# Transformer block with spatial gating, top-k attention and squared-ReLU feed-forward

A Trainium2 kernel in Tile, and a series of changes to it. Each change is traced through the code, then its result is given.

The kernel runs one block on 1024 tokens of width 1024: modulated projections, spatial gating, attention over selected keys, an output projection, and a feed-forward of width 4096. For most products TensorE multiplies float32r operands split into a high and a low part, three matmuls per product into PSUM; ScalarE and VectorE evacuate and split, GpSimd shares the elementwise work, and DMAs from the sync and scalar queues move weights and scratch rows. The feed-forward works on 16 pairs of 128-wide tiles with seven block products instead of eight for most pairs; its activations go through `f_dram`, except for the last pair, which stays in `FL`. The second multiplication takes the pairs in groups, accumulates them into `CC` and `XX`, finishes one more pair separately, normalises each row block and adds the residual. Tile orders all of this by the accesses to each tile, and each tag's `bufs` bounds how many of its tiles are live.

## The inputs

The reference program's inputs, by name, type and shape:

~~~text
x: float32 [1, 1024, 1024]
c: float32 [1, 1024]
positions: int32 [1, 1024]
w_ada: float32 [1, 1024, 6144]
b_ada: float32 [1, 6144]
g_pre_mix: float32 [1, 1024]
w_in: float32 [1, 1024, 2376]
g_sgu_v: float32 [1, 512]
w_spatial: float32 [1, 4, 128, 128]
b_spatial: float32 [1, 4, 128]
g_out_sgu: float32 [1, 512]
g_out_attn: float32 [1, 512]
w_out: float32 [1, 1024, 1024]
g_post_mix: float32 [1, 1024]
g_pre_ffn: float32 [1, 1024]
w_ff1: float32 [1, 1024, 4096]
w_ff2: float32 [1, 4096, 1024]
g_post_ffn: float32 [1, 1024]
~~~

## The kernel

This version passes the check below. Parts that the changes do not touch are left out, as marked.

~~~python
import math
from contextlib import ExitStack
import concourse.bass as bass
import concourse.tile as tile
from concourse import mybir
from concourse._compat import with_exitstack
from concourse.masks import make_identity
F32 = mybir.dt.float32
F32R = mybir.dt.float32r
BF = mybir.dt.bfloat16
I32 = mybir.dt.int32
AF = mybir.ActivationFunctionType
OP = mybir.AluOpType
PSUM = bass.MemoryType.PSUM
P = 128
S = 1024
D = 1024
NB = 8
KD = 8
DFF = 4096
EPS = 1e-6
TOPK = 256
NEG = -3.0e38
BIG = float(2.0 ** 100)
SGN = -2147483648
INV_FREQ = [float.fromhex(h) for h in (
    "0x1.0000000000000p+0", "0x1.8d275e0000000p-3", "0x1.3411900000000p-5", "0x1.ddee9c0000000p-8",
    "0x1.72ba440000000p-10", "0x1.1f91f00000000p-12", "0x1.be21880000000p-15", "0x1.5a0f4e0000000p-17")]
C_U, C_V, C_Q, C_K, C_VAL, C_QI, C_KI = 0, 512, 1024, 1536, 1664, 1792, 2304
@with_exitstack
def trunk(ctx, tc, x, c, positions, w_ada, b_ada, g_pre_mix, w_in, g_sgu_v, w_spatial, b_spatial,
          g_out_sgu, g_out_attn, w_out, g_post_mix, g_pre_ffn, w_ff1, w_ff2, g_post_ffn, out, dbg=None):
    nc = tc.nc
    V, A, G, T = nc.vector, nc.scalar, nc.gpsimd, nc.tensor
# ... lines 35 to 38 left out
    def nm(s):
        uid[0] += 1
        return f"{s}_{uid[0]}"
    def bcast_rows(src, n, parts=P):
        return bass.AP(tensor=src.tensor, offset=src.offset, ap=[[0, parts], [1, n]])
    def rows(src, r0, n):
        return bass.AP(tensor=src.tensor, offset=src.offset + r0 * P, ap=[[P, n], [1, P]])
    cst = ctx.enter_context(tc.tile_pool(name="cst", bufs=1))
    hm = ctx.enter_context(tc.tile_pool(name="hm", bufs=2))
    wp = ctx.enter_context(tc.tile_pool(name="wp", bufs=12))
    rp = ctx.enter_context(tc.tile_pool(name="rp", bufs=2))
    ps = ctx.enter_context(tc.tile_pool(name="ps", bufs=2, space=PSUM))
    def p_mm():
        return ps.tile([P, 512], F32, tag="mm", name=nm("mm"))
    def p_tr():
        return ps.tile([P, 512], F32, tag="tr", name=nm("tr"), bufs=3)
    def p_lg():
        return ps.tile([P, 512], F32, tag="lg", name=nm("lg"), bufs=3)
    def ct(shape, dt, name):
        return cst.tile(shape, dt, tag=name, name=name)
    def push(name, side="left"):
        st = ExitStack()
        return st, st.enter_context(tc.tile_pool(name=name, bufs=1, side=side, reuse_waits="tile"))
    def stage(n):
        tc.cur_priority = n * 100000
    def after(ins, prev):
        if prev is not None:
            tc.add_manual_dep(ins.ins, prev.ins.name,
                              mybir.DependencyInfo(mybir.DependencyClass.NoSync, mybir.DependencyReason.DATA),
                              reason="one activation table at a time")
# ... lines 69 to 74 left out
    V.memset(mhalf, -0.5)
    def rstd_of(dst, ss, n):
        w = ss.shape[-1]
        V.tensor_scalar(dst, ss, 1.0 / n, EPS, op0=OP.mult, op1=OP.add)
        G.tensor_tensor(dst, dst, mhalf[:, :w], op=OP.pow)
    mid_stack, mid = push("mid")
    KS = mid.tile([P, 2, S], F32R, name="KS")
    VV = mid.tile([P, NB, 2, 64], F32, name="VV")
    boff = [P * (b * (b + 1) // 2) for b in range(NB)]
    soff = {b: boff[b] - boff[2] for b in range(2, NB)}
    o0_dram = nc.dram_tensor("o0_scratch", [S, 512], F32, kind="Internal").ap()
    ya_dram = nc.dram_tensor("ya_scratch", [S, 512], F32, kind="Internal").ap()
    b_stack, bp = push("bp", "right")
    BI = bp.tile([P, P * 36], BF, name="BI")
    k_stack, kp = push("kp", "right")
    KI = kp.tile([P, S], F32R, name="KI")
    t0_stack, t0 = push("t0")
    crow = t0.tile([8, P], F32, name="crow")
    nc.scalar.dma_start(crow, rows(c, 0, 8))
    NR = 92
    rtile = t0.tile([NR, P], F32, name="rtile")
    posr = t0.tile([8, P], I32, name="posr")
    XT = {}
    def load_x(j):
        XT[j] = wp.tile([P, D], F32, tag="w", name=nm("x"))
        nc.sync.dma_start(XT[j], x2d[j * P:(j + 1) * P, :])
    ADB = [hm.tile([P, KD, 1024], F32, tag="hm", name=nm("ada")) for _ in range(2)]
    def load_ada(g, ks):
        for k in ks:
            nc.sync.dma_start(ADB[k // 4][:, 2 * (k % 4) + g], w_ada[k * P:(k + 1) * P, g * 1024:(g + 1) * 1024])
# ... lines 105 to 124 left out
    posf = t0.tile([8, P], F32, name="posf")
# ... lines 126 to 128 left out
    ang = t0.tile([P, 8, 8], F32, name="ang")
    for f in range(8):
        V.tensor_scalar(ang[:, :, f], pp[:, :8], INV_FREQ[f], None, op0=OP.mult)
    CS = ct([P, 2, 8, 16], F32, "CS")
    MAGIC = 1.5 * 2.0 ** 23
    c1, c2 = 6.28125, 2029.0 / 2.0 ** 20
    c3 = 2 * math.pi - c1 - c2
    for i, (turn, add) in enumerate(((0.25, math.pi / 2), (0.0, 0.0))):
        n_ = t0.tile([P, 64], F32, name=nm("n"))
# ... lines 138 to 141 left out
        r_ = t0.tile([P, 64], F32, name=nm("r"))
# ... lines 143 to 151 left out
    accs = [t0.tile([P, 1024], F32, tag="adacc", name=nm("adacc"), bufs=2) for _ in range(2)]
# ... lines 153 to 159 left out
    def ada_cols(dst, accs):
        p = p_mm()
        n = 0
        for acc in accs:
            for e in range(acc.shape[-1] // P):
                T.matmul(p[:, n:n + 1], acc[:, e * P:(e + 1) * P], ones, start=True, stop=True)
                n += 1
        V.tensor_copy(dst, p[:, :n])
# ... lines 168 to 175 left out
    def load_w(src, k0, parts, scale=None, nk=2, vec=False, tile_of=None):
        n = sum(q[2] for q in parts)
        r = rp.tile([P, nk, 512], F32, tag="raw", name=nm("raw"))
        for at, col, w in parts:
            nc.sync.dma_start(r[:, :, at:at + w],
                              src[k0 * P:(k0 + nk) * P, col:col + w].rearrange("(k p) n -> p k n", p=P))
        res = []
        for i in range(nk):
            t = tile_of(k0 + i) if tile_of else wp.tile([P, 2, 512], F32R, tag="w", name=nm("w"))
            split_w(t[:, 0, :n], t[:, 1, :n], r[:, i, :n], None if scale is None else scale[:, k0 + i:k0 + i + 1], vec)
            res.append(t)
        return res
    def split_w(hi, lo, r, scale, vec=False):
        if scale is None:
            if vec:
                V.tensor_copy(hi, r)
            else:
                A.activation(hi, r, AF.Copy)
            G.tensor_tensor(lo, r, hi.bitcast(F32), op=OP.subtract)
        else:
            A.activation(hi, r, AF.Copy, scale=scale)
            V.scalar_tensor_tensor(lo, r, scale, hi.bitcast(F32), op0=OP.mult, op1=OP.subtract)
    def w_chunk(src, parts, scale=None, vec=False, tile_of=None):
        res = []
        for k0 in range(0, KD, 2):
            res += load_w(src, k0, parts, scale, vec=vec, tile_of=tile_of)
        return res
    xT = [t0.tile([P, KD, 512], F32, tag="xT", name=nm("xT"), bufs=2) for _ in range(2)]
    hT = [hm.tile([P, 2, KD, 512], F32R, tag="hm", name=nm("hT")) for _ in range(2)]
    ssx = ct([P, 8], F32, "ssx")
    rsx = ct([P, 8], F32, "rsx")
    def pre_norm(j):
# ... lines 208 to 210 left out
        jk = t0.tile([P, 1024], BF, tag="jk", name=nm("jk"), bufs=1)
# ... lines 212 to 227 left out
    def modulate(hh):
        for k in range(KD):
            g, sh = G1[:, k:k + 1], SH1[:, k:k + 1]
            f = t0.tile([P, 512], F32, tag="hf", name=nm("hf"), bufs=2)
            V.tensor_scalar(f, xT[hh][:, k], g, sh, op0=OP.mult, op1=OP.add)
            hi = hT[hh][:, 0, k]
            A.activation(hi, xT[hh][:, k], AF.Identity, scale=g, bias=sh)
            (G if k % 4 == 3 else V).tensor_tensor(hT[hh][:, 1, k], f, hi.bitcast(F32), op=OP.subtract)
    def proj(p, j, wt, n):
        h, t = hT[j // 4], (j % 4) * P
        for k in range(KD):
            lh, ll = h[:, 0, k, t:t + P], h[:, 1, k, t:t + P]
            T.matmul(p[:, :n], lh, wt[k][:, 0, :n], start=k == 0, stop=False)
            T.matmul(p[:, :n], lh, wt[k][:, 1, :n], start=False, stop=False)
            T.matmul(p[:, :n], ll, wt[k][:, 0, :n], start=False, stop=k == KD - 1)
    def rope(t, j, nh, pool):
        q = t.rearrange("p (h e) -> p h e", h=nh)[:, :, 0:16]
        a = pool.tile([P, 8, 16], F32, tag="ropea", name=nm("ra"), bufs=1)[:, :nh]
        b = pool.tile([P, 8, 16], F32, tag="ropeb", name=nm("rb"), bufs=1)[:, :nh]
        cb = CS[:, 0, j, None, :].to_broadcast([P, nh, 16])
        sb = CS[:, 1, j, None, :].to_broadcast([P, nh, 16])
        G.tensor_tensor(a, q, cb, op=OP.mult)
        G.tensor_tensor(b, q, sb, op=OP.mult)
        G.tensor_tensor(q[:, :, 0:8], a[:, :, 0:8], b[:, :, 8:16], op=OP.subtract)
        G.tensor_tensor(q[:, :, 8:16], a[:, :, 8:16], b[:, :, 0:8], op=OP.add)
    def dup_T(p, t, heads):
        for i, h in enumerate(heads):
            T.transpose(p[:, i * P:(i + 1) * P], t[:, h].rearrange("p w e -> p (w e)"), ident)
    WI = ct([P, NB, 8], F32, "WI")
# ... lines 257 to 261 left out
    for j in range(NB):
# ... lines 263 to 266 left out
        kv = t0.tile([P, 3, 2, 64], F32, tag="kv", name=nm("kv"), bufs=2)
# ... lines 268 to 280 left out
    def q_stack(pool, q, grp, qs):
        qd = pool.tile([P, 4, 2, 64], F32, tag="qd", name=nm("qd"), bufs=1)
        qv = q[:, grp * 256:grp * 256 + 256].rearrange("p (h e) -> p h e", h=4)
        G.tensor_copy(qd, qv[:, :, None, :].to_broadcast([P, 4, 2, 64]))
        pt = p_tr()
        dup_T(pt, qd, range(4))
        A.activation(qs[:, 0], pt, AF.Copy)
        V.tensor_tensor(qs[:, 1], pt, qs[:, 0].bitcast(F32), op=OP.subtract)
        return qs
    def chunks(n):
        m = -(-n // 512)
        return [(i * (n // m), n // m) for i in range(m)]
    t0_stack.close()
    sc_stack, scp = push("scp")
    SC = scp.tile([P, P * 33], F32, name="SC")
    u_stack, up = push("up")
    gvb = up.tile([P, 512], F32, name="gvb")
    nc.sync.dma_start(gvb, bcast_rows(g_sgu_v, 512))
    wsp = wp.tile([P, 4, P], F32, tag="w", name="wsp")
# ... lines 300 to 302 left out
    WM = up.tile([P, 4, P], F32, name="WM")
# ... lines 304 to 315 left out
    QI = {}
    IB = (7, 6, 5, 4, 3, 2)
    def qi_proj(b):
        p = p_mm()
        proj(p, b, wC0, 512)
        QI[b] = ip.tile([P, 512], F32, tag="qi", name=nm("qi"), bufs=3)
        A.activation(QI[b], p, AF.Copy)
        rope(QI[b], b, 8, kp)
    def index(b):
# ... lines 325 to 327 left out
        for grp in range(2):
            qs = q_stack(ip, QI[b], grp, ip.tile([P, 2, 512], F32R, tag="qs", name=nm("qs"), bufs=2))
            for h4 in range(4):
                h = grp * 4 + h4
                r = ip.tile([P, 1024], F32, tag="relu", name=nm("relu"), bufs=2)
# ... lines 333 to 343 left out
    for i, b in enumerate(IB):
        if i == 0:
            qi_proj(IB[0])
            qi_proj(IB[1])
            qi_proj(IB[2])
        elif i + 2 < len(IB):
            qi_proj(IB[i + 2])
        index(b)
    i_stack.close()
    k_stack.close()
    q_st, qp = push("qp", "right")
    p2_stack, p2 = push("p2", "right")
    mod2 = ct([P, 32], F32, "mod2")
    def ada_sum(g):
        acc = wp.tile([P, 1024], F32, tag="w", name=nm("adacc"))
        for k in range(KD):
            t = wp.tile([P, 1024], F32, tag="w", name=nm("ada"))
            nc.sync.dma_start(t, w_ada[k * P:(k + 1) * P, g * 1024:g * 1024 + 1024])
            if k == 0:
                V.tensor_scalar(acc, t, cact[:, 0:1], None, op0=OP.mult)
            else:
                V.scalar_tensor_tensor(acc, t, cact[:, k:k + 1], acc, op0=OP.mult, op1=OP.add)
        return acc
    G2 = ct([P, 8], F32, "G2")
    SH2 = ct([P, 8], F32, "SH2")
    gate = ct([P, 2, 8], F32, "gate")
    ADA = {}
    def ada_use(g):
        m = mod2[:, (g - 2) * 8:(g - 2) * 8 + 8]
        ada_cols(m, (ADA[g],))
        if g == 3:
            V.tensor_tensor(SH2, m, cols[:, 32:40], op=OP.add)
        elif g == 4:
            V.scalar_tensor_tensor(G2, m, 1.0, cols[:, 40:48], op0=OP.add, op1=OP.add)
            V.tensor_tensor(G2, G2, cols[:, 56:64], op=OP.mult)
        else:
            i, b0, g0 = (0, 24, 76) if g == 2 else (1, 48, 84)
            V.tensor_tensor(gate[:, i], m, cols[:, b0:b0 + 8], op=OP.add)
            V.tensor_tensor(gate[:, i], gate[:, i], cols[:, g0:g0 + 8], op=OP.mult)
    def gate_rows(dst, i):
        for hh in range(2):
            p = p_tr()
            for k in range(4):
                T.matmul(p[:, k * P:(k + 1) * P], gate[:, i, hh * 4 + k:hh * 4 + k + 1].to_broadcast([P, P]), ident,
                         start=True, stop=True)
            A.activation(dst[:, hh * 512:hh * 512 + 512], p, AF.Copy)
    stage(4)
    ssv = ct([P, NB, 4], F32, "ssv")
    ssa = ct([P, NB, 2], F32, "ssa")
    def gating(cc, j, p):
        uv = up.tile([P, 512], F32, tag="uv", name=nm("uv"), bufs=2)
        ge = A.activation(uv, p, AF.Gelu_apprx_tanh)
        vn = up.tile([P, 2, P], F32, tag="vn", name=nm("vn"), bufs=2)
        ss = ssv[:, j, 2 * cc:2 * cc + 2]
        for i in range(2):
            v = uv[:, 256 + i * P:256 + (i + 1) * P]
            V.tensor_tensor_reduce(vn[:, i], v, v, scale=1.0, scalar=0.0, op0=OP.mult, op1=OP.add,
                                   accum_out=ss[:, i:i + 1])
        rstd_of(ss, ss, P)
        G.tensor_tensor(vn.rearrange("p a b -> p (a b)"), uv[:, 256:], gvb[:, cc * 256:cc * 256 + 256], op=OP.mult)
        pg = p_mm()
        ya = up.tile([P, 2, P], F32, tag="ya", name=nm("ya"), bufs=2)
        for i in range(2):
# ... lines 407 to 410 left out
            V.scalar_tensor_tensor(ya[:, i], pg[:, i * P:(i + 1) * P], cols[:, 72 + g:73 + g],
                                   uv[:, i * P:(i + 1) * P], op0=OP.add, op1=OP.mult)
        A.activation(vn.rearrange("p a b -> p (a b)"), ya.rearrange("p a b -> p (a b)"), AF.Square,
                     accum_out=ssa[:, j, cc:cc + 1])
        nc.sync.dma_start(ya_dram[j * P:(j + 1) * P, 256 * cc:256 * cc + 256], ya.rearrange("p a b -> p (a b)"))
        return ge
    pend = []
    for cc in range(2):
        wt = w_chunk(w_in, [(0, C_U + 256 * cc, 256), (256, C_V + 256 * cc, 256)])
        for j in range(NB):
            p = p_mm()
            proj(p, j, wt, 512)
            pend.append((cc, j, p))
            if len(pend) > 1:
                gating(*pend.pop(0))
    last_gelu = gating(*pend.pop(0))
    wQ = w_chunk(w_in, [(0, C_Q, 512)])
    QT = {}
    OB = (0, 1, 7, 6, 5, 4, 3, 2)
    def q_proj(b):
        p = p_mm()
        proj(p, b, wQ, 512)
        QT[b] = qp.tile([P, 512], F32, tag="q", name=nm("q"), bufs=8)
        A.activation(QT[b], p, AF.Copy)
        rope(QT[b], b, 8, qp)
# ... lines 436 to 438 left out
    def junk(b):
        return BI[:, boff[b]:boff[b] + P * (b + 1)]
    groups = [([6, 7], {6}), ([4, 5], {5}), ([2, 3], {3})]
    GT = []
    for gi, (bs, on_act) in enumerate(groups):
        n = len(bs)
        cnt = ct([P, n], F32, f"cnt{gi}")
        sg = ct([P, n], F32, f"sg{gi}")
        kk = ct([P, n], F32, f"kk{gi}")
        kd = ct([P, n], F32, f"kd{gi}")
        th = ct([P, n], I32, f"th{gi}")
        dd = ct([P, n], I32, f"dd{gi}")
        GT.append((cnt, sg, kk, kd, th, dd))
    def score(b):
        return SC[:, soff[b]:soff[b] + P * (b + 1)]
    def count_d(b, thr, dst):
        V.tensor_scalar(junk(b), score(b), thr, None, op0=OP.is_ge, op1=OP.add, accum_out=dst)
    def select(gi):
        bs, on_act = groups[gi]
        cnt, sg, kk, kd, th, dd = GT[gi]
        for i, b in enumerate(bs):
            n = P * (b + 1)
# ... lines 461 to 465 left out
            if b in on_act:
                V.tensor_scalar(kk[:, i:i + 1], kd[:, i:i + 1], 2.0, -n - 1.5, op0=OP.mult, op1=OP.add)
            else:
                V.tensor_copy(kk[:, i:i + 1], kd[:, i:i + 1])
            V.memset(th[:, i:i + 1], (1 << 30) | (SGN if b in on_act else 0))
            V.tensor_scalar(score(b), score(b), sg[:, i:i + 1], None, op0=OP.mult)
        for bit in range(30, -1, -1):
            for i, b in enumerate(bs):
                t = th[:, i:i + 1].bitcast(F32)
                if b in on_act:
                    A.activation(junk(b), score(b), AF.Sign, bias=t, scale=1.0, accum_out=cnt[:, i:i + 1])
                else:
                    count_d(b, t, cnt[:, i:i + 1])
            V.tensor_tensor(dd, cnt, kk, op=OP.is_lt)
            V.scalar_tensor_tensor(th, dd, bit, th, op0=OP.logical_shift_left, op1=OP.bitwise_xor)
            if bit:
                V.tensor_scalar(th, th, 1 << (bit - 1), None, op0=OP.bitwise_or)
        n = len(bs)
        lo = ct([P, n], I32, f"lo{gi}")
        hi = ct([P, n], I32, f"hi{gi}")
        cy = ct([P, n], I32, f"cy{gi}")
        V.tensor_scalar(th, th, 0x7FFFFFFF, None, op0=OP.bitwise_and)
        V.tensor_scalar(lo, th, 0xFFF, None, op0=OP.bitwise_and)
        V.tensor_scalar(hi, th, 12, None, op0=OP.logical_shift_right)
        V.tensor_scalar(cy, lo, 4095, None, op0=OP.is_equal)
        V.tensor_tensor(hi, hi, cy, op=OP.add)
# ... lines 492 to 494 left out
        for i, b in enumerate(bs):
# ... lines 496 to 499 left out
            V.tensor_tensor(dd[:, s], cnt[:, s], kd[:, s], op=OP.is_ge)
            V.copy_predicated(th[:, s], dd[:, s], hi[:, s])
        tf = ct([P, n], F32, f"tf{gi}")
        V.tensor_tensor(tf, th.bitcast(F32), sg, op=OP.mult)
        for i, b in enumerate(bs):
            w = P * (b + 1)
# ... lines 506 to 509 left out
            eq = up.tile([P, 1024], BF, tag="uv", name=nm("eq"), bufs=2)[:, :w]
            V.tensor_scalar(lt, sc, tf[:, s], None, op0=OP.is_lt, op1=OP.add, accum_out=cnt[:, s])
            V.tensor_scalar(eq, sc, tf[:, s], BIG, op0=OP.is_equal, op1=OP.mult)
            V.tensor_tensor_scan(sc, eq, eq, 0.0, op0=OP.add, op1=OP.max)
# ... lines 514 to 522 left out
    select(2)
    u_stack.close()
    sc_stack.close()
    stage(6)
    o_stack, op_ = push("op")
    gout = cols[:, 64:72]
    sso = ct([P, NB, 2], F32, "sso")
    mT = {}
    rsa = ct([P, NB], F32, "rsa")
    ssb = ct([P, NB], F32, "ssb")
    rsb = ct([P, NB], F32, "rsb")
    mxs = ct([P, 2, NB, 8], F32, "mxs")
    sms = ct([P, NB, 8], F32, "sms")
    def merge_T(j, half, src):
        h, t = j // 4, (j % 4) * P
        if h not in mT:
            mT[h] = hm.tile([P, 2, KD, 512], F32R, tag="hm", name=nm("mT"))
        p = p_tr()
        for i in range(4):
            T.transpose(p[:, i * P:(i + 1) * P], src[:, i * P:(i + 1) * P], ident)
        p4 = p.rearrange("p (k t) -> p k t", k=4)
        hi = mT[h][:, 0, half * 4:half * 4 + 4, t:t + P]
        A.activation(hi, p4, AF.Copy)
        V.tensor_tensor(mT[h][:, 1, half * 4:half * 4 + 4, t:t + P], p4, hi.bitcast(F32), op=OP.subtract)
    units = [(b, grp, pair) for b in OB for grp in range(2) for pair in range(2)]
    QS, LT, YB, PO, FM = {}, {}, {}, {}, {}
    def logits(u):
# ... lines 550 to 552 left out
        for h2 in range(2):
            h4 = pair * 2 + h2
            h = grp * 4 + h4
            L = wp.tile([P, 1024], F32, tag="w", name=nm("L"))[:, :P * (b + 1)]
            top = 3e38
            for i, (c0, cw) in enumerate(ch):
# ... lines 559 to 561 left out
                V.tensor_tensor_reduce(L[:, c0:c0 + cw], pl, bias[:, c0:c0 + cw], scale=-0.125, scalar=top,
                                       op0=OP.add, op1=OP.min, accum_out=mxs[:, i, b, h:h + 1])
                top = mxs[:, i, b, h:h + 1]
            ex = A.activation(L, L, AF.Exp, scale=-1.0, bias=top, accum_out=sms[:, b, h:h + 1])
            after(ex, last_gelu)
            LT[u, h2] = L
    def values(u):
# ... lines 569 to 573 left out
        for s0 in range(0, ns, 2):
            cnt_s = min(2, ns - s0)
            pt = probs_T(u, s0, cnt_s)
            e = p2.tile([P, 512], F32, tag="pT", name=nm("pT"), bufs=3)
            wd = cnt_s * 256
            A.activation(e[:, :wd], pt[:, :wd], AF.Copy)
            for si in range(cnt_s):
                for h2 in range(2):
                    o = (pair * 2 + h2) * 64
                    first = pair == 0 and s0 + si + h2 == 0
                    mm = T.matmul(po[:, o:o + 64], e[:, (si * 2 + h2) * P:(si * 2 + h2 + 1) * P], VV[:, s0 + si, grp],
                                  start=first, stop=pair == 1 and s0 + si == ns - 1 and h2 == 1)
                    if first:
                        FM[b, grp] = mm
                    else:
                        after(mm, FM[b, grp])
        if pair == 1:
            normed(yb_of(b)[:, grp * 256:grp * 256 + 256].rearrange("p (h e) -> p h e", h=4),
                   po[:, :256].rearrange("p (h e) -> p h e", h=4), b, grp * 4, 4)
    def probs_T(u, s0, cnt_s):
        pt = p_tr()
        for si in range(cnt_s):
            for h2 in range(2):
                T.transpose(pt[:, (si * 2 + h2) * P:(si * 2 + h2 + 1) * P],
                            LT[u, h2][:, (s0 + si) * P:(s0 + si + 1) * P], ident)
        return pt
    def yb_of(b):
        if b not in YB:
            YB[b] = p2.tile([P, 512], F32, tag="yb", name=nm("yb"), bufs=3)
        return YB[b]
    def normed(dst, src, b, h, n):
        V.reciprocal(sms[:, b, h:h + n], sms[:, b, h:h + n])
        V.tensor_tensor(dst, src, sms[:, b, h:h + n, None].to_broadcast([P, n, 64]), op=OP.mult)
    def finish(b):
        yb = YB[b]
        jb = p2.tile([P, 512], BF, tag="jb", name=nm("jb"), bufs=2)
        A.activation(jb, yb, AF.Square, accum_out=ssb[:, b:b + 1])
        rstd_of(rsb[:, b:b + 1], ssb[:, b:b + 1], 512)
        V.tensor_scalar(yb, yb, rsb[:, b:b + 1], None, op0=OP.mult)
        merge_T(b, 1, yb)
    def finish_a(b):
        ya = p2.tile([P, 512], F32, tag="yb", name=nm("ya"), bufs=3)
        nc.sync.dma_start(ya, ya_dram[b * P:(b + 1) * P, :])
        V.tensor_tensor(rsa[:, b:b + 1], ssa[:, b, 0:1], ssa[:, b, 1:2], op=OP.add)
        rstd_of(rsa[:, b:b + 1], rsa[:, b:b + 1], 512)
        V.tensor_scalar(ya, ya, rsa[:, b:b + 1], None, op0=OP.mult)
        merge_T(b, 0, ya)
    def stack_for(u):
        if u < len(units) and units[u][2] == 0:
            b, grp, _ = units[u]
            QS[b, grp] = q_stack(p2, QT[b], grp, wp.tile([P, 2, 512], F32R, tag="w", name=nm("qs")))
    def oproj(p, j, wt):
        h, t = mT[j // 4], (j % 4) * P
        for k in range(KD):
            lh, ll = h[:, 0, k, t:t + P], h[:, 1, k, t:t + P]
            T.matmul(p, lh, wt[k][:, 0], start=k == 0, stop=False)
            T.matmul(p, lh, wt[k][:, 1], start=False, stop=False)
            T.matmul(p, ll, wt[k][:, 0], start=False, stop=k == KD - 1)
    def oproj0(j):
        p = p_mm()
        oproj(p, j, WO[0])
        o0 = p2.tile([P, 512], F32, tag="yb", name=nm("o0"), bufs=3)
        A.activation(o0, p, AF.Copy)
        jk = p2.tile([P, 512], BF, tag="jb", name=nm("jk"), bufs=2)
        A.activation(jk, o0, AF.Square, accum_out=sso[:, j, 0:1])
        nc.sync.dma_start(o0_dram[j * P:(j + 1) * P, :], o0)
    WO = {}
    def wo_tile(k):
        if k < 6:
            return op_.tile([P, 2, 512], F32R, tag="wo", name=nm("wo"), bufs=6)
        return wp.tile([P, 2, 512], F32R, tag="w", name=nm("wo"))
# ... lines 645 to 647 left out
    for u, (b, grp, pair) in enumerate(units):
        if u + 1 < len(units):
            logits(u + 1)
        values(u)
# ... lines 652 to 656 left out
        if u in (16, 20, 24):
            ADA[u // 4 - 2] = ada_sum(u // 4 - 2)
        if u % 4 == 0 and u:
            finish(OB[u // 4 - 1])
        if u == 14:
            WO[0] = w_chunk(w_out, [(0, 0, 512)], gout, tile_of=wo_tile)
        if u >= 19 and u % 2:
            oproj0(OB[(u - 19) // 2])
    finish(OB[-1])
    oproj0(OB[-1])
    o_stack.close()
    p2_stack.close()
    q_st.close()
    b_stack.close()
    mid_stack.close()
    stage(8)
    late = ctx.enter_context(tc.tile_pool(name="late", bufs=1, side="left", reuse_waits="tile"))
    g2b = late.tile([P, D], F32, name="g2b")
    fa_stack, fa = push("fa", "right")
    TT2 = fa.tile([P, 2, 4, 512], F32R, name="TT2")
    TT3 = fa.tile([P, 2, 4, 512], F32R, name="TT3")
    fc_stack, fc = push("fc")
    l2_stack, l2 = push("l2")
    g1b = l2.tile([P, D], F32, name="g1b")
    gate_rows(g1b, 0)
    def split(hi, lo, src, eng):
        A.activation(hi, src, AF.Copy)
        eng.tensor_tensor(lo, src, hi.bitcast(F32), op=OP.subtract)
    rso = ct([P, NB], F32, "rso")
    ss2 = ct([P, NB], F32, "ss2")
    rs2 = ct([P, NB], F32, "rs2")
    HB = {}
    def h2_block(j, y):
        t = (j % 4) * P
        hh = j // 4
        if hh not in HB:
            HB[hh] = hm.tile([P, 2, KD, 512], F32R, tag="hm", name=nm("hb"))
        f = l2.tile([P, KD, P], F32, tag="x1", name=nm("f"), bufs=3)
        for half in range(2):
# ... lines 696 to 700 left out
            if half == 0:
                for i in range(4):
                    A.activation(f[:, i, :], p[:, i * P:(i + 1) * P], AF.Identity, scale=G2[:, i:i + 1],
                                 bias=SH2[:, i:i + 1])
            else:
                V.tensor_tensor(f[:, ks], p.rearrange("p (k t) -> p k t", k=4), G2[:, ks, None].to_broadcast([P, 4, P]),
                                op=OP.mult)
# ... lines 708 to 715 left out
        t1 = l2.tile([P, 4, P], F32, tag="t1", name=nm("t1"), bufs=1)
# ... lines 717 to 726 left out
    for j in range(NB):
        xt = l2.tile([P, D], F32, tag="x", name=nm("x"), bufs=2)
        nc.sync.dma_start(xt, x2d[j * P:(j + 1) * P, :])
        o0 = l2.tile([P, 512], F32, tag="o0", name=nm("o0"), bufs=2)
        nc.sync.dma_start(o0, o0_dram[j * P:(j + 1) * P, :])
        p = p_mm()
        oproj(p, j, wo)
        jk = l2.tile([P, 1024], BF, tag="jk", name=nm("jk"), bufs=1)
        A.activation(jk[:, 0:512], p, AF.Square, accum_out=sso[:, j, 1:2])
        V.tensor_tensor(rso[:, j:j + 1], sso[:, j, 0:1], sso[:, j, 1:2], op=OP.add)
        rstd_of(rso[:, j:j + 1], rso[:, j:j + 1], D)
        x1 = l2.tile([P, D], F32, tag="x1", name=nm("x1"), bufs=3)
        V.scalar_tensor_tensor(x1[:, 0:512], o0, rso[:, j:j + 1], g1b[:, 0:512], op0=OP.mult, op1=OP.mult)
        V.scalar_tensor_tensor(x1[:, 512:], p, rso[:, j:j + 1], g1b[:, 512:], op0=OP.mult, op1=OP.mult)
        V.tensor_tensor(x1, x1, xt, op=OP.add)
        nc.sync.dma_start(out2d[j * P:(j + 1) * P, :], x1)
        jk2 = l2.tile([P, 1024], BF, tag="jk", name=nm("jk2"), bufs=1)
        A.activation(jk2, x1, AF.Square, accum_out=ss2[:, j:j + 1])
        rstd_of(rs2[:, j:j + 1], ss2[:, j:j + 1], D)
        V.tensor_scalar(xt, x1, rs2[:, j:j + 1], None, op0=OP.mult)
        h2_block(j, xt)
    l2_stack.close()
    stage(9)
    fd_stack, fd = push("fd")
    TT4 = fd.tile([P, 2, 4, 512], F32R, name="TT4")
    NP = DFF // (2 * P)
    f_dram = [nc.dram_tensor(f"f_scratch{i}", [P, S], F32, kind="Internal").ap() for i in range(2 * NP)]
    BANK = (p_lg, p_tr, p_mm, p_lg, p_tr, p_mm, p_lg, p_tr)
    nbank = [0]
    def bank():
        nbank[0] += 1
        return BANK[(nbank[0] - 1) % 8]()
    B11, B21 = (HB[0][:, :, i * 4:i * 4 + 4] for i in range(2))
    T1, B22 = (HB[1][:, :, i * 4:i * 4 + 4] for i in range(2))
    def ctile():
        return fc.tile([P, 512], F32, tag="c", name=nm("c"), bufs=6)
    def wtile():
        return wp.tile([P, 2, 4, P], F32R, tag="w", name=nm("w"))
    def load_w1(pi):
        r = []
        for kh in range(2):
            t = rp.tile([P, 4, 2 * P], F32, tag="raw", name=nm("raw"))
            nc.sync.dma_start(t, w1[kh * 512:(kh + 1) * 512, pi * 2 * P:(pi + 1) * 2 * P].rearrange(
                "(k p) n -> p k n", p=P))
            r.append(t)
        return {(fi, kh): r[kh][:, :, fi * P:(fi + 1) * P] for fi in range(2) for kh in range(2)}
    def wsplit(src, eng):
        t = wtile()
        split(t[:, 0], t[:, 1], src, eng)
        return t
    def product(p, a, b, start=True, stop=True):
        for k in range(4):
            T.matmul(p, a[:, 0, k], b[:, 0, k], start=start and k == 0, stop=False)
            T.matmul(p, a[:, 0, k], b[:, 1, k], start=False, stop=False)
            T.matmul(p, a[:, 1, k], b[:, 0, k], start=False, stop=stop and k == 3)
    def store_f(f, pi, fi, th):
        ft = 2 * pi + fi
        if pi == NP - 1:
            return
        nc.scalar.dma_start(f_dram[ft][:, th * 512:(th + 1) * 512], f)
    def relu2(f, src):
        V.scalar_tensor_tensor(f, src, 0.0, src, op0=OP.max, op1=OP.mult)
    NF = 2
    part, AW = {}, {}
    for pi in range(NF):
        raw = load_w1(pi)
        AW[pi] = {key: wsplit(raw[key], G) for key in raw}
        for fi in range(2):
            p = bank()
            product(p, AW[pi][fi, 0], B11)
            part[pi, fi] = ctile()
            A.activation(part[pi, fi], p, AF.Copy)
            p = bank()
            product(p, AW[pi][fi, 1], B21)
            f = ctile()
            V.tensor_tensor(f, part[pi, fi], p, op=OP.add)
            relu2(f, f)
            store_f(f, pi, fi, 0)
    for pi in range(NF):
        for fi in range(2):
            p = bank()
            product(p, AW[pi][fi, 0], T1, stop=False)
            product(p, AW[pi][fi, 1], B22, start=False)
            f = part[pi, fi]
            V.tensor_tensor(f, f, p, op=OP.add)
            relu2(f, f)
            store_f(f, pi, fi, 1)
    for k in range(4):
        t = fd.tile([P, 512], F32, tag="s", name=nm("t4"), bufs=4)
# ... lines 816 to 819 left out
    def dtile():
        return fd.tile([P, 512], F32, tag="d", name=nm("d"), bufs=5)
    def stile():
        return fd.tile([P, 4, P], F32, tag="s", name=nm("s"), bufs=4)
    for pi in range(NF, NP):
        if pi == 5:
            ADA[5] = ada_sum(5)
        if pi == 8:
            ada_use(5)
            gate_rows(g2b, 1)
        raw = load_w1(pi)
        a11, a12, a21, a22 = raw[0, 0], raw[0, 1], raw[1, 0], raw[1, 1]
# ... lines 832 to 845 left out
        w22 = wsplit(a22, G)
        last = pi == NP - 1
        order = (6, 7, 4, 1, 5, 2, 3) if last else (1, 5, 6, 7, 4, 2, 3)
        AB = {1: (w11, B11), 5: (ws1, T1), 6: (ws2, TT2), 7: (ws3, TT3), 4: (w22, TT4), 2: (w12, B21), 3: (ws4, B22)}
        pp_ = {}
        for i in order:
            pp_[i] = bank()
            product(pp_[i], *AB[i])
        p1, p5, u2, u3 = ctile(), ctile(), ctile(), ctile()
        A.activation(p1, pp_[1], AF.Copy)
        A.activation(p5, pp_[5], AF.Copy)
        V.tensor_tensor(u2, p1, pp_[6], op=OP.add)
        V.tensor_tensor(u3, u2, pp_[7], op=OP.add)
        if last:
            FL = [wp.tile([P, 2, 512], F32, tag="w", name=nm("fl")) for _ in range(2)]
            f11, f12, f21, f22 = (FL[fi][:, th] for fi in range(2) for th in range(2))
        else:
            f21, f22, f11, f12 = dtile(), dtile(), dtile(), dtile()
        V.tensor_tensor(f21, u3, pp_[4], op=OP.subtract)
        relu2(f21, f21)
        store_f(f21, pi, 1, 0)
        G.tensor_tensor(f22, u3, p5, op=OP.add)
        relu2(f22, f22)
        store_f(f22, pi, 1, 1)
        V.tensor_tensor(f11, p1, pp_[2], op=OP.add)
        relu2(f11, f11)
        store_f(f11, pi, 0, 0)
        G.tensor_tensor(u2, u2, p5, op=OP.add)
        V.tensor_tensor(f12, u2, pp_[3], op=OP.add)
        relu2(f12, f12)
        store_f(f12, pi, 0, 1)
    fa_stack.close()
    fd_stack.close()
    fc_stack.close()
    stage(10)
    fb = ctx.enter_context(tc.tile_pool(name="fb", bufs=1, side="left", reuse_waits="tile"))
    CC = hm.tile([P, 2, 4, 2, 512], F32, tag="hm", name=nm("cc"))
    XX = hm.tile([P, 4, 4, 512], F32, tag="hm", name=nm("xx"))
    TO = {2: lambda t: CC[:, 0, t, 0], 3: lambda t: CC[:, 0, t, 1], 4: lambda t: CC[:, 1, t, 0],
          7: lambda t: CC[:, 1, t, 1], 1: lambda t: XX[:, 0, t], 5: lambda t: XX[:, 1, t], 6: lambda t: XX[:, 2, t]}
    rsf = ct([P, NB], F32, "rsf")
    GP = 3
    SQ = [fb.tile([P, 512], F32, tag="s", name=nm("s"), bufs=2 * GP)]
    jk0 = [fb.tile([P, 512], BF, tag="jk", name=nm("jk"), bufs=2)]
    def load_pair(pi):
        a, b = {}, {}
        for fi in range(2):
            ft = 2 * pi + fi
            if pi == NP - 1:
                rf = FL[fi]
            else:
                rf = fb.tile([P, 2, 512], F32, tag="r", name=nm("rf"), bufs=16)
                nc.sync.dma_start(rf, f_dram[ft].rearrange("p (t n) -> p t n", t=2))
            rw = fb.tile([P, 2, 512], F32, tag="r", name=nm("rw"), bufs=16)
            nc.sync.dma_start(rw, w2[ft * P:(ft + 1) * P, :].rearrange("p (t n) -> p t n", t=2))
            for i in range(2):
                a[i, fi] = rf[:, i]
                b[fi, i] = rw[:, i]
        return a, b
    def stile2():
        return SQ.pop() if SQ else fb.tile([P, 512], F32, tag="s", name=nm("s"), bufs=2 * GP)
    def fsplit(src, eng):
        t = wp.tile([P, 2, 512], F32R, tag="w", name=nm("w"))
        split(t[:, 0], t[:, 1], src, eng)
        return t
    def combine(o, x, y, op, eng):
        eng.tensor_tensor(o, x, y, op=op)
        return o
    pairs = [NP - 1] + list(range(NP - 2))
    SIZES = (1, 3, 3, 3, 3, 2)
    groups2 = [pairs[sum(SIZES[:i]):sum(SIZES[:i + 1])] for i in range(len(SIZES))]
    for gi, prs in enumerate(groups2):
        L = {pr: load_pair(pr) for pr in prs}
        St = {}
        for i in (1, 2, 5, 6, 3, 7, 4):
            ops = {}
            for pr in prs:
                a, b = L[pr]
                if i == 1:
                    x, y = a[0, 0], b[0, 0]
# ... lines 926 to 936 left out
                elif i == 4:
                    x = a[1, 1]
                    y = combine(b[1, 0], St[6, pr][1], b[1, 0], OP.subtract, G)
                else:
                    x = combine(a[0, 0], a[0, 0], a[1, 0], OP.subtract, V)
                    y = combine(b[0, 1], b[1, 1], b[0, 1], OP.subtract, G)
                St[i, pr] = (x, y)
                ops[pr] = (fsplit(x, V), fsplit(y, G))
            for t in range(4):
                p = bank()
                n = 0
                for pr in prs:
                    x, y = ops[pr]
                    for qa, qb in ((0, 0), (0, 1), (1, 0)):
                        T.matmul(p, x[:, qa, t * P:(t + 1) * P], y[:, qb], start=n == 0, stop=n == 3 * len(prs) - 1)
                        n += 1
                o = TO[i](t)
                if gi == 0:
                    A.activation(o, p, AF.Copy)
                else:
                    V.tensor_tensor(o, o, p, op=OP.add)
    for t in range(4):
        e = (V, G)[t % 2]
        o = {i: TO[i](t) for i in TO}
        e.tensor_tensor(o[2], o[2], o[1], op=OP.add)
        e.tensor_tensor(o[6], o[6], o[1], op=OP.add)
        e.tensor_tensor(o[7], o[7], o[6], op=OP.add)
        e.tensor_tensor(o[4], o[7], o[4], op=OP.subtract)
        e.tensor_tensor(o[7], o[7], o[5], op=OP.add)
        e.tensor_tensor(o[3], o[3], o[6], op=OP.add)
        e.tensor_tensor(o[3], o[3], o[5], op=OP.add)
    a, b = load_pair(NP - 2)
    fa_ = {key: fsplit(a[key], V) for key in a}
    fb_ = {key: fsplit(b[key], G) for key in b}
    XV = (4, 5, 6, 7)
    sq = ct([P, NB, 2], F32, "sq")
    for j in range(NB):
        th, t = j // 4, j % 4
        x1 = wp.tile([P, D], F32, tag="w", name=nm("x1"))
        nc.sync.dma_start(x1, out2d[j * P:(j + 1) * P, :])
        for dh in range(2):
            p = bank()
            n = 0
            for fi in range(2):
                x, y = fa_[th, fi], fb_[fi, dh]
                for qa, qb in ((0, 0), (0, 1), (1, 0)):
                    T.matmul(p, x[:, qa, t * P:(t + 1) * P], y[:, qb], start=n == 0, stop=n == 5)
                    n += 1
            V.tensor_tensor(CC[:, th, t, dh], CC[:, th, t, dh], p, op=OP.add)
            jk = jk0.pop() if jk0 else fb.tile([P, 512], BF, tag="jk", name=nm("jk"), bufs=2)
            A.activation(jk, CC[:, th, t, dh], AF.Square, accum_out=sq[:, j, dh:dh + 1])
        V.tensor_tensor(rsf[:, j:j + 1], sq[:, j, 0:1], sq[:, j, 1:2], op=OP.add)
        rstd_of(rsf[:, j:j + 1], rsf[:, j:j + 1], D)
        for dh in range(2):
            a, xh = CC[:, th, t, dh], x1[:, dh * 512:dh * 512 + 512]
            V.scalar_tensor_tensor(a, a, rsf[:, j:j + 1], g2b[:, dh * 512:dh * 512 + 512], op0=OP.mult, op1=OP.mult)
            (V if dh == 1 and j in XV else G).tensor_tensor(a, a, xh, op=OP.add)
            nc.sync.dma_start(out2d[j * P:(j + 1) * P, dh * 512:dh * 512 + 512], a)
_INS = ["x", "c", "positions", "w_ada", "b_ada", "g_pre_mix", "w_in", "g_sgu_v", "w_spatial", "b_spatial",
        "g_out_sgu", "g_out_attn", "w_out", "g_post_mix", "g_pre_ffn", "w_ff1", "w_ff2", "g_post_ffn"]
_OUTS = [((1, 1024, 1024), "float32")]
def kernel(**inputs):
    import numpy as _np
    import concourse.bacc as _bacc
    import concourse.tile as _tile
    from concourse import mybir as _mybir
    from concourse.bass_utils import run_bass_kernel_spmd as _run
    nc = _bacc.Bacc("TRN2", target_bir_lowering=False, num_devices=1)
    arrays, args = {}, []
    for name in _INS:
        a = _np.ascontiguousarray(inputs[name])
        arrays[f"in_{name}_dram"] = a
        args.append(nc.dram_tensor(f"in_{name}_dram", a.shape, _mybir.dt.from_np(a.dtype), kind="ExternalInput").ap())
    for i, (shape, dtype) in enumerate(_OUTS):
        dt = _mybir.dt.from_np(_np.dtype(dtype))
        args.append(nc.dram_tensor(f"out_{i}_dram", shape, dt, kind="ExternalOutput").ap())
# ... lines 1013 to 1017 left out
~~~

## The check

Each version is built for the chip and then run in the instruction-level simulator with its race detector on. The run must end, and the outputs must be finite and agree with the reference within bounds. A version can fail by a data race (a PSUM bank conflict among them), a semaphore race, a deadlock, NaN or inf, wrong values, a read of memory that it has not written, or a refusal by the build. The simulator fills memory that was never written with NaN and refuses most reads of bytes that still belong to an earlier tile. Tile gives a tile its slot at its first write; tiles of one tag take their slots in the order in which the code first writes them, while other ready work may be reordered; a deadlock over slots is found when the kernel is built.

## Change 1, to the kernel above

~~~diff
--- before.py
+++ after.py
@@ -891,12 +891,9 @@
         a, b = {}, {}
         for fi in range(2):
             ft = 2 * pi + fi
-            if pi == NP - 1:
-                rf = FL[fi]
-            else:
-                rf = fb.tile([P, 2, 512], F32, tag="r", name=nm("rf"), bufs=16)
-                nc.sync.dma_start(rf, f_dram[ft].rearrange("p (t n) -> p t n", t=2))
-            rw = fb.tile([P, 2, 512], F32, tag="r", name=nm("rw"), bufs=16)
+            rf = fb.tile([P, 2, 512], F32, tag="rf", name=nm("rf"), bufs=8)
+            nc.sync.dma_start(rf, f_dram[ft].rearrange("p (t n) -> p t n", t=2))
+            rw = fb.tile([P, 2, 512], F32, tag="rw", name=nm("rw"), bufs=8)
             nc.sync.dma_start(rw, w2[ft * P:(ft + 1) * P, :].rearrange("p (t n) -> p t n", t=2))
             for i in range(2):
                 a[i, fi] = rf[:, i]
~~~

The change makes `load_pair` read every pair's activations from `f_dram`, where the last pair came from `FL`, and splits tag `r` into `rf` and `rw` of eight slots each. Two things are to be checked: whether `store_f` has written every row of `f_dram` that `load_pair` reads, and whether eight slots per tag serve the loads that neighbouring groups of `groups2` hold live.

`NP` is 4096 / 256 = 16, and `pairs` starts with `NP - 1`, so group 0 is pair 15 alone. `load_pair(15)` now reads `f_dram[30]` and `f_dram[31]`. The function that writes `f_dram` is `store_f`, and it still begins with `if pi == NP - 1:` and `return`. For pair 15 the feed-forward loop puts `f11`, `f12`, `f21`, `f22` into the two `FL` tiles, and all four `store_f` calls return without a DMA. Entries 0 to 29 get both halves; entries 30 and 31 get nothing and keep the fill of memory that was never written, which is NaN.

A pair takes two `rf` and two `rw` tiles, so a group of three takes six of eight in each tag. The next group gets two and waits for the rest. A group's products read only that group's loads, so no slot is awaited by its own holder, and the kernel builds.

The run then reaches the load of `f_scratch30` for the first group and reads a tensor that is NaN throughout.

Verdict: it produces NaN or inf.

Result: the version produced NaN or inf.

~~~text
NonfiniteError: f_scratch30 has 131072 nan elements, 100%
~~~

## Change 2, to the kernel above

~~~diff
--- before.py
+++ after.py
@@ -883,10 +883,11 @@
     XX = hm.tile([P, 4, 4, 512], F32, tag="hm", name=nm("xx"))
     TO = {2: lambda t: CC[:, 0, t, 0], 3: lambda t: CC[:, 0, t, 1], 4: lambda t: CC[:, 1, t, 0],
           7: lambda t: CC[:, 1, t, 1], 1: lambda t: XX[:, 0, t], 5: lambda t: XX[:, 1, t], 6: lambda t: XX[:, 2, t]}
+    ssf = ct([P, NB], F32, "ssf")
     rsf = ct([P, NB], F32, "rsf")
     GP = 3
     SQ = [fb.tile([P, 512], F32, tag="s", name=nm("s"), bufs=2 * GP)]
-    jk0 = [fb.tile([P, 512], BF, tag="jk", name=nm("jk"), bufs=2)]
+    jk0 = [fb.tile([P, 1024], BF, tag="jk", name=nm("jk"), bufs=1)]
     def load_pair(pi):
         a, b = {}, {}
         for fi in range(2):
@@ -968,10 +969,9 @@
     a, b = load_pair(NP - 2)
     fa_ = {key: fsplit(a[key], V) for key in a}
     fb_ = {key: fsplit(b[key], G) for key in b}
-    XV = (4, 5, 6, 7)
-    sq = ct([P, NB, 2], F32, "sq")
     for j in range(NB):
         th, t = j // 4, j % 4
+        acc = CC[:, th, t].rearrange("p c n -> p (c n)")
         x1 = wp.tile([P, D], F32, tag="w", name=nm("x1"))
         nc.sync.dma_start(x1, out2d[j * P:(j + 1) * P, :])
         for dh in range(2):
@@ -983,15 +983,12 @@
                     T.matmul(p, x[:, qa, t * P:(t + 1) * P], y[:, qb], start=n == 0, stop=n == 5)
                     n += 1
             V.tensor_tensor(CC[:, th, t, dh], CC[:, th, t, dh], p, op=OP.add)
-            jk = jk0.pop() if jk0 else fb.tile([P, 512], BF, tag="jk", name=nm("jk"), bufs=2)
-            A.activation(jk, CC[:, th, t, dh], AF.Square, accum_out=sq[:, j, dh:dh + 1])
-        V.tensor_tensor(rsf[:, j:j + 1], sq[:, j, 0:1], sq[:, j, 1:2], op=OP.add)
-        rstd_of(rsf[:, j:j + 1], rsf[:, j:j + 1], D)
-        for dh in range(2):
-            a, xh = CC[:, th, t, dh], x1[:, dh * 512:dh * 512 + 512]
-            V.scalar_tensor_tensor(a, a, rsf[:, j:j + 1], g2b[:, dh * 512:dh * 512 + 512], op0=OP.mult, op1=OP.mult)
-            (V if dh == 1 and j in XV else G).tensor_tensor(a, a, xh, op=OP.add)
-            nc.sync.dma_start(out2d[j * P:(j + 1) * P, dh * 512:dh * 512 + 512], a)
+        jk = jk0.pop() if jk0 else fb.tile([P, 1024], BF, tag="jk", name=nm("jk"), bufs=1)
+        A.activation(jk, acc, AF.Square, accum_out=ssf[:, j:j + 1])
+        rstd_of(rsf[:, j:j + 1], ssf[:, j:j + 1], D)
+        V.scalar_tensor_tensor(acc, acc, rsf[:, j:j + 1], g2b, op0=OP.mult, op1=OP.mult)
+        V.tensor_tensor(acc, acc, x1, op=OP.add)
+        nc.sync.dma_start(out2d[j * P:(j + 1) * P, :], acc)
 _INS = ["x", "c", "positions", "w_ada", "b_ada", "g_pre_mix", "w_in", "g_sgu_v", "w_spatial", "b_spatial",
         "g_out_sgu", "g_out_attn", "w_out", "g_post_mix", "g_pre_ffn", "w_ff1", "w_ff2", "g_post_ffn"]
 _OUTS = [((1, 1024, 1024), "float32")]
~~~

The change replaces the per-half closing normalisation with one over the full row `acc`, using a single `Square` into `ssf`, a one-slot `jk` of 1024 columns and one store. Two things are to be checked: whether `acc` views both halves of `CC[:, th, t]` in the column order of `g2b` and `x1`, and whether the single `jk` slot is released between iterations, the `jk0` tile included.

`CC` is `[P, 2, 4, 2, 512]`, so `CC[:, th, t]` is two runs of 512 with `dh` outermost. The pattern `"p c n -> p (c n)"` puts element `n` of half `dh` at column `512 * dh + n`, where the replaced lines took `g2b` and `x1`. `Square` reads both halves, so it follows both additions into `CC[:, th, t, dh]`. `ssf[:, j:j + 1]` gets the sum over 1024 columns, which matches `D` in `rstd_of`. The Trainium skill ("ScalarE activation tables: per-element evaluation and per-set limits") says that the accumulator adds the fp32 results along the free dimension, so the BF type of `jk` does not touch the sum.

No line reads `jk`; its one access is the write by `Square`, after which the slot is free. The `jk0` tile takes the slot at `j = 0`, `pop()` empties the list, and iterations 1 to 7 create new tiles, each waiting only for the preceding `Square`. One tile of 1024 BF columns is 2 KiB, as two of 512 were. `XV` and `sq` were used only in the replaced lines.

Verdict: it passes the check.

Result: the version passed the check.

## Change 3, on top of change 2

~~~diff
--- before.py
+++ after.py
@@ -672,7 +672,7 @@
     stage(8)
     late = ctx.enter_context(tc.tile_pool(name="late", bufs=1, side="left", reuse_waits="tile"))
     g2b = late.tile([P, D], F32, name="g2b")
-    fa_stack, fa = push("fa", "right")
+    fa_stack, fa = push("fa")
     TT2 = fa.tile([P, 2, 4, 512], F32R, name="TT2")
     TT3 = fa.tile([P, 2, 4, 512], F32R, name="TT3")
     fc_stack, fc = push("fc")
@@ -781,8 +781,6 @@
             T.matmul(p, a[:, 1, k], b[:, 0, k], start=False, stop=stop and k == 3)
     def store_f(f, pi, fi, th):
         ft = 2 * pi + fi
-        if pi == NP - 1:
-            return
         nc.scalar.dma_start(f_dram[ft][:, th * 512:(th + 1) * 512], f)
     def relu2(f, src):
         V.scalar_tensor_tensor(f, src, 0.0, src, op0=OP.max, op1=OP.mult)
@@ -856,11 +854,7 @@
         A.activation(p5, pp_[5], AF.Copy)
         V.tensor_tensor(u2, p1, pp_[6], op=OP.add)
         V.tensor_tensor(u3, u2, pp_[7], op=OP.add)
-        if last:
-            FL = [wp.tile([P, 2, 512], F32, tag="w", name=nm("fl")) for _ in range(2)]
-            f11, f12, f21, f22 = (FL[fi][:, th] for fi in range(2) for th in range(2))
-        else:
-            f21, f22, f11, f12 = dtile(), dtile(), dtile(), dtile()
+        f21, f22, f11, f12 = dtile(), dtile(), dtile(), dtile()
         V.tensor_tensor(f21, u3, pp_[4], op=OP.subtract)
         relu2(f21, f21)
         store_f(f21, pi, 1, 0)
@@ -874,9 +868,9 @@
         V.tensor_tensor(f12, u2, pp_[3], op=OP.add)
         relu2(f12, f12)
         store_f(f12, pi, 0, 1)
-    fa_stack.close()
     fd_stack.close()
     fc_stack.close()
+    fa_stack.close()
     stage(10)
     fb = ctx.enter_context(tc.tile_pool(name="fb", bufs=1, side="left", reuse_waits="tile"))
     CC = hm.tile([P, 2, 4, 2, 512], F32, tag="hm", name=nm("cc"))
@@ -885,18 +879,12 @@
           7: lambda t: CC[:, 1, t, 1], 1: lambda t: XX[:, 0, t], 5: lambda t: XX[:, 1, t], 6: lambda t: XX[:, 2, t]}
     ssf = ct([P, NB], F32, "ssf")
     rsf = ct([P, NB], F32, "rsf")
-    GP = 3
-    SQ = [fb.tile([P, 512], F32, tag="s", name=nm("s"), bufs=2 * GP)]
-    jk0 = [fb.tile([P, 1024], BF, tag="jk", name=nm("jk"), bufs=1)]
     def load_pair(pi):
         a, b = {}, {}
         for fi in range(2):
             ft = 2 * pi + fi
-            if pi == NP - 1:
-                rf = FL[fi]
-            else:
-                rf = fb.tile([P, 2, 512], F32, tag="r", name=nm("rf"), bufs=16)
-                nc.sync.dma_start(rf, f_dram[ft].rearrange("p (t n) -> p t n", t=2))
+            rf = fb.tile([P, 2, 512], F32, tag="r", name=nm("rf"), bufs=16)
+            nc.sync.dma_start(rf, f_dram[ft].rearrange("p (t n) -> p t n", t=2))
             rw = fb.tile([P, 2, 512], F32, tag="r", name=nm("rw"), bufs=16)
             nc.sync.dma_start(rw, w2[ft * P:(ft + 1) * P, :].rearrange("p (t n) -> p t n", t=2))
             for i in range(2):
@@ -904,7 +892,7 @@
                 b[fi, i] = rw[:, i]
         return a, b
     def stile2():
-        return SQ.pop() if SQ else fb.tile([P, 512], F32, tag="s", name=nm("s"), bufs=2 * GP)
+        return fb.tile([P, 512], F32, tag="s", name=nm("s"), bufs=2 * GP)
     def fsplit(src, eng):
         t = wp.tile([P, 2, 512], F32R, tag="w", name=nm("w"))
         split(t[:, 0], t[:, 1], src, eng)
@@ -912,9 +900,9 @@
     def combine(o, x, y, op, eng):
         eng.tensor_tensor(o, x, y, op=op)
         return o
-    pairs = [NP - 1] + list(range(NP - 2))
-    SIZES = (1, 3, 3, 3, 3, 2)
-    groups2 = [pairs[sum(SIZES[:i]):sum(SIZES[:i + 1])] for i in range(len(SIZES))]
+    GP = 3
+    pairs = list(range(NP - 1))
+    groups2 = [pairs[i:i + GP] for i in range(0, len(pairs), GP)]
     for gi, prs in enumerate(groups2):
         L = {pr: load_pair(pr) for pr in prs}
         St = {}
@@ -966,7 +954,7 @@
         e.tensor_tensor(o[7], o[7], o[5], op=OP.add)
         e.tensor_tensor(o[3], o[3], o[6], op=OP.add)
         e.tensor_tensor(o[3], o[3], o[5], op=OP.add)
-    a, b = load_pair(NP - 2)
+    a, b = load_pair(NP - 1)
     fa_ = {key: fsplit(a[key], V) for key in a}
     fb_ = {key: fsplit(b[key], G) for key in b}
     for j in range(NB):
@@ -983,7 +971,7 @@
                     T.matmul(p, x[:, qa, t * P:(t + 1) * P], y[:, qb], start=n == 0, stop=n == 5)
                     n += 1
             V.tensor_tensor(CC[:, th, t, dh], CC[:, th, t, dh], p, op=OP.add)
-        jk = jk0.pop() if jk0 else fb.tile([P, 1024], BF, tag="jk", name=nm("jk"), bufs=1)
+        jk = fb.tile([P, 1024], BF, tag="jk", name=nm("jk"), bufs=1)
         A.activation(jk, acc, AF.Square, accum_out=ssf[:, j:j + 1])
         rstd_of(rsf[:, j:j + 1], ssf[:, j:j + 1], D)
         V.scalar_tensor_tensor(acc, acc, rsf[:, j:j + 1], g2b, op0=OP.mult, op1=OP.mult)
~~~

The change moves `fa` to the left side and closes it last, stores the last pair to `f_dram` instead of keeping it in `FL`, and regroups the pairs in threes with the last one finished separately. Two things are to be checked: whether the left-side pools are closed in the reverse of their opening order, and whether `groups2` and `load_pair(NP - 1)` take each stored pair exactly once.

`push` has `side="left"` as its default, so the left side opens `late`, `fa`, `fc`, `l2`. `l2_stack` closes before `fd` opens, and then `fd_stack`, `fc_stack`, `fa_stack` close: the exact reverse. `late` stays underneath until `ctx` ends, and `fb` opens on top of it. No pushed pool lies on the right side here, since `p2_stack`, `q_st` and `b_stack` closed before `stage(8)`, so moving the 32 KiB of `TT2` and `TT3` leaves the total unchanged.

`pairs` is `list(range(NP - 1))`, 0 to 14, cut into five full groups of three, and `load_pair(NP - 1)` takes 15. All 16 pairs are taken once. `store_f` has lost its early return, so the four `dtile()` results of pair 15 reach `f_dram[30]` and `f_dram[31]`, both halves each, and the load depends on those stores.

A group loads 3 × 4 = 12 tiles into the 16 slots of tag `r`. Tag `s` has `2 * GP` = 6 slots, two per pair; `GP` is assigned before `stile2` is first called. Group 0 copies into `TO[i](t)`, and later groups add.

Verdict: it passes the check.

Result: the version passed the check.

## Change 4, on top of change 3

~~~diff
--- before.py
+++ after.py
@@ -670,7 +670,7 @@
     b_stack.close()
     mid_stack.close()
     stage(8)
-    late = ctx.enter_context(tc.tile_pool(name="late", bufs=1, side="left", reuse_waits="tile"))
+    late = ctx.enter_context(tc.tile_pool(name="late", bufs=1, reuse_waits="tile"))
     g2b = late.tile([P, D], F32, name="g2b")
     fa_stack, fa = push("fa")
     TT2 = fa.tile([P, 2, 4, 512], F32R, name="TT2")
@@ -872,7 +872,7 @@
     fc_stack.close()
     fa_stack.close()
     stage(10)
-    fb = ctx.enter_context(tc.tile_pool(name="fb", bufs=1, side="left", reuse_waits="tile"))
+    fb = ctx.enter_context(tc.tile_pool(name="fb", bufs=1, reuse_waits="tile"))
     CC = hm.tile([P, 2, 4, 2, 512], F32, tag="hm", name=nm("cc"))
     XX = hm.tile([P, 4, 4, 512], F32, tag="hm", name=nm("xx"))
     TO = {2: lambda t: CC[:, 0, t, 0], 3: lambda t: CC[:, 0, t, 1], 4: lambda t: CC[:, 1, t, 0],
@@ -883,16 +883,16 @@
         a, b = {}, {}
         for fi in range(2):
             ft = 2 * pi + fi
-            rf = fb.tile([P, 2, 512], F32, tag="r", name=nm("rf"), bufs=16)
+            rf = fb.tile([P, 2, 512], F32, tag="rf", name=nm("rf"), bufs=8)
             nc.sync.dma_start(rf, f_dram[ft].rearrange("p (t n) -> p t n", t=2))
-            rw = fb.tile([P, 2, 512], F32, tag="r", name=nm("rw"), bufs=16)
+            rw = fb.tile([P, 2, 512], F32, tag="rw", name=nm("rw"), bufs=8)
             nc.sync.dma_start(rw, w2[ft * P:(ft + 1) * P, :].rearrange("p (t n) -> p t n", t=2))
             for i in range(2):
                 a[i, fi] = rf[:, i]
                 b[fi, i] = rw[:, i]
         return a, b
     def stile2():
-        return fb.tile([P, 512], F32, tag="s", name=nm("s"), bufs=2 * GP)
+        return fb.tile([P, 512], F32, tag="s", name=nm("s"), bufs=5)
     def fsplit(src, eng):
         t = wp.tile([P, 2, 512], F32R, tag="w", name=nm("w"))
         split(t[:, 0], t[:, 1], src, eng)
@@ -900,7 +900,7 @@
     def combine(o, x, y, op, eng):
         eng.tensor_tensor(o, x, y, op=op)
         return o
-    GP = 3
+    GP = 2
     pairs = list(range(NP - 1))
     groups2 = [pairs[i:i + GP] for i in range(0, len(pairs), GP)]
     for gi, prs in enumerate(groups2):
~~~

The change drops the explicit side of `late` and `fb`, splits tag `r` into `rf` and `rw` of eight slots each, cuts tag `s` to five slots and groups pairs by two. Two things are to be checked: whether five `s` slots serve all the tiles a group of two holds live in `St`, and whether eight slots each of `rf` and `rw` serve the loads outstanding across groups.

The version it starts from gives tag `s` `2 * GP` slots with `GP = 3`: two scratch tiles per pair, one for `x` and one for `y`. With `GP = 2`, `groups2` cuts pairs 0 to 14 into seven groups of two and one of one, so a group holds at most 2 × 2 = 4 tiles of tag `s` live. Five slots hold all four at once. The fifth can go to the next group's first sum, and the current group needs no further slot to finish and release its own.

`load_pair` makes two `rf` and two `rw` tiles. A group of two takes four of the eight slots in each tag, so the next group's loads fit beside it. The group after that waits for the oldest four, whose readers need no later load. The closing `load_pair(NP - 1)` asks for two of each.

The two tags together are 16 tiles of 4 KiB, the same 64 KiB that `r` had, and `s` shrinks by 2 KiB. `stop` is set at `n == 3 * len(prs) - 1`, so the last group of one pair also ends its accumulation. Without an explicit side `late` is still opened before `fa`, `fc`, `l2` and `fd` and closed after them, and `fb` opens when they are all closed, so the stack order holds.

Verdict: it passes the check.

Result: the version passed the check.

## Change 5, to the kernel above

~~~diff
--- before.py
+++ after.py
@@ -874,9 +874,9 @@
         V.tensor_tensor(f12, u2, pp_[3], op=OP.add)
         relu2(f12, f12)
         store_f(f12, pi, 0, 1)
-    fa_stack.close()
     fd_stack.close()
     fc_stack.close()
+    fa_stack.close()
     stage(10)
     fb = ctx.enter_context(tc.tile_pool(name="fb", bufs=1, side="left", reuse_waits="tile"))
     CC = hm.tile([P, 2, 4, 2, 512], F32, tag="hm", name=nm("cc"))
@@ -891,11 +891,8 @@
         a, b = {}, {}
         for fi in range(2):
             ft = 2 * pi + fi
-            if pi == NP - 1:
-                rf = FL[fi]
-            else:
-                rf = fb.tile([P, 2, 512], F32, tag="r", name=nm("rf"), bufs=16)
-                nc.sync.dma_start(rf, f_dram[ft].rearrange("p (t n) -> p t n", t=2))
+            rf = fb.tile([P, 2, 512], F32, tag="r", name=nm("rf"), bufs=16)
+            nc.sync.dma_start(rf, f_dram[ft].rearrange("p (t n) -> p t n", t=2))
             rw = fb.tile([P, 2, 512], F32, tag="r", name=nm("rw"), bufs=16)
             nc.sync.dma_start(rw, w2[ft * P:(ft + 1) * P, :].rearrange("p (t n) -> p t n", t=2))
             for i in range(2):
@@ -903,7 +900,7 @@
                 b[fi, i] = rw[:, i]
         return a, b
     def stile2():
-        return SQ.pop() if SQ else fb.tile([P, 512], F32, tag="s", name=nm("s"), bufs=2 * GP)
+        return fb.tile([P, 512], F32, tag="s", name=nm("s"), bufs=2 * GP)
     def fsplit(src, eng):
         t = wp.tile([P, 2, 512], F32R, tag="w", name=nm("w"))
         split(t[:, 0], t[:, 1], src, eng)
@@ -911,9 +908,9 @@
     def combine(o, x, y, op, eng):
         eng.tensor_tensor(o, x, y, op=op)
         return o
-    pairs = [NP - 1] + list(range(NP - 2))
-    SIZES = (1, 3, 3, 3, 3, 2)
-    groups2 = [pairs[sum(SIZES[:i]):sum(SIZES[:i + 1])] for i in range(len(SIZES))]
+    GP = 3
+    pairs = list(range(NP - 1))
+    groups2 = [pairs[i:i + GP] for i in range(0, len(pairs), GP)]
     for gi, prs in enumerate(groups2):
         L = {pr: load_pair(pr) for pr in prs}
         St = {}
~~~

The change closes `fa_stack` after `fd_stack` and `fc_stack`, makes `load_pair` always read `f_dram`, stops `stile2` from using `SQ`, and groups `range(NP - 1)` in threes. Two things are to be checked: whether `groups2` and the closing `load_pair(NP - 2)` together take each of the `NP` pairs exactly once, and whether `store_f` has written every part of `f_dram` that is loaded.

`NP` is 16, so `pairs` is 0 to 14, and `range(0, 15, 3)` makes five groups of three; the last is 12, 13, 14. The closing call is still `load_pair(NP - 2)`, pair 14, and its products are added to `CC[:, th, t, dh]` a second time. Pair 15 is in no group and in no other call. Its tiles 30 and 31 go with rows 3840 to 4095 of `w2`, which never enter the sum, while rows 3584 to 3839 enter twice.

`store_f` returns for `pi == NP - 1` and writes both halves of entries 0 to 29. The highest entry loaded is 2 × 14 + 1 = 29, so every loaded part has been written and no NaN enters. The `FL` tiles hold pair 15, and nothing reads them after `relu2`.

The rest ends cleanly: `fa` is on the right, so its close does not interleave with `fd` and `fc`; three pairs use 12 of 16 `r` slots and `2 * GP` = 6 `s` slots; the unused `SQ` tile is never written and takes none. The run ends with finite output, and every row of `out` is normalised from a wrong sum.

Verdict: it gives wrong values.

Result: the version gave wrong values.

~~~text
output 0 (1, 1024, 1024): relative error 3.303e-01 (under 2e-2 is asked for); farthest at (0, 38, 996): -36.07466125488281 for 173.1125946044922
~~~
